# A change to a kernel

A Trainium2 kernel in raw Bass. Each change is traced through the code before it is run; then its result is given, and at the end why.

## The inputs

From the reference program:

~~~python
D_MODEL = 1024
BATCH = 1
SEQ = 1024
DEPTH = 1
DEC_BATCH = 8
DEC_SEQ = 4
PAST_LEN = 4096
PAGE_SIZE = 128
NSA_HEADS = 8
NSA_KV_HEADS = 2
NSA_GROUP = NSA_HEADS // NSA_KV_HEADS
HEAD_DIM = 64
CMP_BLOCK = 32
CMP_STRIDE = 16
CMP_HIDDEN = 2 * HEAD_DIM
SEL_BLOCK = 64
N_SEL = 16
WINDOW = 512
Q_BLOCK = 128
ROPE_THETA = 10000.0
HGRN_HEADS = 4
HGRN_DK = 128
HGRN_DV = 128
HGRN_CHUNK = 64
N_GROUPS = 4
EXPERTS_PER_GROUP = 8
N_EXPERTS = N_GROUPS * EXPERTS_PER_GROUP
TOP_K_EXPERTS = 2
D_EXPERT = 512
MOE_BLOCK = 128
NSA_WIDTH = NSA_HEADS * HEAD_DIM
KV_WIDTH = 2 * NSA_KV_HEADS * HEAD_DIM
HGRN_KW = HGRN_HEADS * HGRN_DK
HGRN_VW = HGRN_HEADS * HGRN_DV
IN_SPLITS = (NSA_WIDTH, KV_WIDTH, KV_WIDTH, KV_WIDTH, 3 * NSA_HEADS, HGRN_KW, HGRN_KW, HGRN_VW, HGRN_VW, D_MODEL, D_MODEL)
IN_WIDTH = sum(IN_SPLITS)
NORM_EPS = 1e-6
NEG = -1e9
BIG = 1e9
kernel_name = "nsa_hgrn2_hmoe_hybrid_step"
~~~

The reference program's inputs, by name, type and shape:

~~~text
x_prompt: float32 [1, 1024, 1024]
x_sample: float32 [8, 4, 1024]
cache_cmp_kv: float32 [1, 320, 128, 2, 2, 64]
cache_slc_kv: float32 [1, 320, 128, 2, 2, 64]
cache_win_kv: float32 [1, 8, 512, 2, 2, 64]
state_hgrn: float32 [1, 8, 4, 128, 128]
page_table: int32 [8, 32]
norm1: float32 [1, 1024]
w_in: float32 [1, 1024, 5400]
cmp_pe: float32 [1, 2, 32, 64]
cmp_w1: float32 [1, 2, 2048, 128]
cmp_b1: float32 [1, 2, 128]
cmp_w2: float32 [1, 2, 128, 64]
cmp_b2: float32 [1, 2, 64]
hgrn_lb_logits: float32 [2, 512]
hgrn_gnorm: float32 [1, 128]
w_proj_a: float32 [1, 512, 1024]
w_proj_b: float32 [1, 512, 1024]
w_out: float32 [1, 1024, 1024]
norm2: float32 [1, 1024]
w_router_group: float32 [1, 1024, 4]
b_router_group: float32 [1, 4]
w_router_expert: float32 [1, 4, 1024, 8]
b_router_expert: float32 [1, 4, 8]
w_exp_gate: float32 [1, 32, 1024, 512]
w_exp_up: float32 [1, 32, 1024, 512]
w_exp_down: float32 [1, 32, 512, 1024]
final_norm: float32 [1024]
~~~

## The kernel

This version passes the check below. Parts that the changes do not touch are left out, as marked.

~~~python
import math
from contextlib import ExitStack
import numpy as np
import concourse.bass as bass
from concourse import mybir
from concourse.alu_op_type import AluOpType as ALU
ACT = mybir.ActivationFunctionType
AX = mybir.AxisListType
F32 = mybir.dt.float32
I32 = mybir.dt.int32
U32 = mybir.dt.uint32
P = 128
D = 1024
KD = D // P
SEQ = 1024
NSEQ, NNEW = 8, 4
NSMP = NSEQ * NNEW
QT = SEQ // P
NT = QT + 1
TPAD = NT * P
HD = 64
HEADS, KVH, GRP = 8, 2, 4
# ... lines 23 to 30 left out
NBLK = PAST // SBLK + 1
HH, DK = 4, 128
SUB = 16
ZC = 1304
ZCH = 326
NE, NG, EPG, DE = 32, 4, 8, 512
NOVER = (2 * (SEQ + NSMP)) // (P + 1)
NB = NE + NOVER
# ... lines 39 to 47 left out
        self.arena = ctx.enter_context(nc.sbuf_tensor("arena", [P, self.words], F32))
        self.ps = ctx.enter_context(nc.psum_tensor("ps", [P, 8, 512], F32))
        self.low, self.high = 0, self.words
# ... lines 51 to 54 left out
        self.eps = self.keep(1)
    def buf(self, *shape, parts=P):
        n = math.prod(shape)
        a = self.arena[0:parts, self.low:self.low + n]
        self.low += n
        assert self.low <= self.high, (self.low, self.high)
        return shaped(a, shape)
# ... lines 62 to 66 left out
    def sem(self, name):
        group = self.sems[self.stages % 2]
        if self.taken == len(group):
            group.append(self.ctx.enter_context(self.nc.semaphore(name)))
        self.taken += 1
        return group[self.taken - 1]
# ... lines 73 to 76 left out
    def stage(self, **programs):
        for e in self.programs:
            self.programs[e].append(programs.get(e))
        self.used.append(self.sems[self.stages % 2][:self.taken])
        self.low = self.taken = 0
        self.stages += 1
# ... lines 83 to 117 left out
class Steps:
    def __init__(self, eng, sem, per=0, i=0):
        self.eng, self.sem, self.per, self.i, self.n = eng, sem, per, i, 0
    def __call__(self, ins):
        self.n += 1
        ins.then_inc(self.sem, 1)
        self.eng.wait_ge(self.sem, self.i * self.per + self.n)
    def close(self):
        assert not self.per or self.n == self.per, (self.n, self.per)
def tile(i):
    return bass.ds(i * P, P)
# ... lines 129 to 138 left out
    gain_loaded, x_loaded = k.sem("n_gain_loaded"), [k.sem(f"n_x_loaded{u}") for u in (0, 1)]
    squared, h_ready = k.sem("n_squared"), k.sem("n_h_ready")
    transposed, copied = k.sem("n_transposed"), k.sem("n_copied")
    step_sem = k.sem("n_step")
# ... lines 143 to 149 left out
    def scalar(act):
        for t in range(NT):
            act.wait_ge(x_loaded[t % 2], 16 * (t // 2 + 1))
            if t >= 2:
                act.wait_ge(transposed, t - 1)
            nc.scalar.activation(h[:, t % 2], x[:, t % 2], ACT.Square,
                                 accum_out=ss[:, t % 2, 0:1]).then_inc(squared, 1)
            if t == 0:
                act.wait_ge(eps_ready, 1)
            act.wait_ge(squared, 2 * t + 1)
            nc.scalar.activation(ss[:, t % 2, 1:2], ss[:, t % 2, 0:1], ACT.Sqrt, scale=1.0 / D, bias=k.eps
                                 ).then_inc(squared, 1)
    def vector(dve):
        step = Steps(dve, step_sem)
# ... lines 164 to 185 left out
    k.stage(sync=sync, scalar=scalar, vector=vector, tensor=tensor)
# ... lines 187 to 221 left out
    def scalar(act):
        act.sem_inc(act_copied, 1)
        for u in range(2):
            act.sem_inc(stored[u], 16)
        with act.Fori(0, rounds) as i:
            for u in range(2):
                act.wait_ge(stored[u], 16 * i + 16)
                for t in range(0, NT, 2):
                    act.wait_ge(multiplied, (2 * i + u) * NT + t + 1)
                    nc.scalar.activation(z[:, u, t], k.ps[:, bank(t), 0:width], ACT.Copy
                                         ).then_inc(act_copied, 1)
                act.wait_ge(act_copied, (2 * i + u + 1) * NA + 1)
                act.wait_ge(dve_copied, (2 * i + u + 1) * NV + 1)
                act.dma_start(out.rearrange("(t p) (c n) -> p t c n", p=P, n=width)[:, :, bass.ds(2 * i + u, 1), :]
                              .rearrange("p t o n -> p t (o n)"),
                              z[:, u]).then_inc(stored[u], 16)
        for u in range(2):
            act.wait_ge(stored[u], 16 * rounds + 16)
# ... lines 240 to 247 left out
    k.stage(sync=sync, tensor=tensor, scalar=scalar, vector=vector)
def project_columns_stage(k, hT, w, out, blocks):
    nc = k.nc
    W3 = TPAD // 3
# ... lines 252 to 277 left out
    def scalar(act):
        act.sem_inc(act_copied, 4)
        for u in range(2):
            act.sem_inc(stored[u], 16)
        with act.Fori(0, rounds) as i:
            for u in range(2):
                act.wait_ge(stored[u], 16 * i + 16)
                for g in (0, 2):
                    act.wait_ge(multiplied, (2 * i + u) * 3 + g + 1)
                    nc.scalar.activation(z[:, u, g * W3:(g + 1) * W3], k.ps[:, 3 * u + g, 0:W3], ACT.Copy
                                         ).then_inc(act_copied, 1)
                act.wait_ge(act_copied, (2 * i + u) * 2 + 6)
                act.wait_ge(dve_copied, (2 * i + u) + 3)
                act.dma_start(out[bass.ds(2 * i + u, 1)].rearrange("o p n -> (o p) n"), z[:, u]
                              ).then_inc(stored[u], 16)
        for u in range(2):
            act.wait_ge(stored[u], 16 * rounds + 16)
# ... lines 295 to 301 left out
    k.stage(sync=sync, tensor=tensor, scalar=scalar, vector=vector)
def rotary_stage(k, d, res, ident):
# ... lines 304 to 310 left out
    stored, step_sem, rows_out = k.sem("r_stored"), k.sem("r_step"), k.sem("r_rows_out")
# ... lines 312 to 316 left out
            sp.dma_start(z, d["zn"][tile(i), :]).then_inc(z_loaded, 16)
            sp.dma_start(tab, d["rope"][tile(i), :]).then_inc(z_loaded, 16)
        sp.wait_ge(stored, 32 * NT + 32)
        for src, new_p, new_s in ((d["zn"][:, 512:512 + KVW], "cmp_p", "cmp_s"), (d["slc_rows"], "slc_p", "slc_s")):
# ... lines 321 to 327 left out
    def vector(dve):
        nc.vector.memset(res["kwT"][:, 0:WINDOW], 0.0)
        nc.vector.memset(res["vw"][:, 0:WINDOW // P, :], 0.0)
        with dve.Fori(0, NT) as i:
# ... lines 332 to 337 left out
            x1, x2 = rin[:, :, 0:H2], rin[:, :, H2:HD]
# ... lines 339 to 367 left out
    def scalar(act):
        act.sem_inc(stored, 32)
        with act.Fori(0, NT) as i:
            act.wait_ge(transposed, i + 1)
            nc.scalar.activation(res["qT"][:, :, tile(i)], k.ps[:, 0].rearrange("p (j n) -> p j n", j=4), ACT.Copy
                                 ).then_inc(act_copied, 1)
            nc.scalar.activation(res["ksT"][:, tile(i)], k.ps[:, 2, 0:P], ACT.Copy).then_inc(act_copied, 1)
            nc.scalar.activation(res["kwT"][:, bass.ds(i * P + WINDOW, P)], k.ps[:, 2, P:2 * P], ACT.Copy
                                 ).then_inc(act_copied, 1)
            act.wait_ge(act_copied, 3 * i + 3)
            act.wait_ge(dve_copied, 4 * i + 8)
            act.dma_start(d["slc_rows"][tile(i), :], skv).then_inc(stored, 16)
            act.dma_start(d["win_rows"][tile(i), :], wkv).then_inc(stored, 16)
    k.stage(sync=sync, vector=vector, tensor=tensor, scalar=scalar)
class Compress:
    def __init__(self, k, d, name, halves, chunks, ident, ckT, cv):
        self.k, self.d, self.ident, self.ckT, self.cv = k, d, ident, ckT, cv
# ... lines 385 to 393 left out
        self.cubed, self.sigmoid_ready, self.hid_ready = s("cubed"), s("sigmoid_ready"), s("hid_ready")
        self.kv_summed, self.ckv_ready, self.step = s("kv_summed"), s("ckv_ready"), s("c_step")
# ... lines 396 to 398 left out
        for to, src in ((self.w1, d["cmp_w1"].rearrange("p (c j n) -> p c j n", c=2, j=16)),
                        (self.w2, d["cmp_w2"].rearrange("p (c n) -> p c n", c=2)), (self.b1, d["cmp_b1"]),
                        (self.pe, d["pe"].rearrange("p (c j) -> p c j", c=2)), (self.b2k, d["cmp_b2k"]),
                        (self.b2v, d["cmp_b2v"].partition_broadcast(P).rearrange("p o n -> p (o n)"))):
            sp.dma_start(to, src).then_inc(self.params_loaded, 16)
    def pe_start(self, pe):
        nc, ps = self.k.nc, self.k.ps
# ... lines 406 to 425 left out
        nc, ps, n = self.k.nc, self.k.ps, self.n
# ... lines 427 to 462 left out
        nc, ps, w = self.k.nc, self.k.ps, KVH * self.n
# ... lines 464 to 470 left out
    def scalar(self, act, it):
        nc = self.k.nc
        for c in range(2):
            self.copies(act, it, c, 0)
            act.wait_ge(self.cubed, it * 2 + c + 1)
            nc.scalar.activation(self.t, self.t, ACT.Sigmoid, scale=2.0 * math.sqrt(2.0 / math.pi)
                                 ).then_inc(self.sigmoid_ready, 1)
    def vector(self, dve, it):
        nc, ps, n = self.k.nc, self.k.ps, self.n
        step = Steps(dve, self.step, 6 + self.halves, it)
# ... lines 481 to 502 left out
def prompt_compress_stage(k, d, res, ident):
# ... lines 504 to 507 left out
    rows_loaded = k.sem("pc_rows_loaded")
# ... lines 509 to 517 left out
    def scalar(act):
        comp.act_start(act)
        comp.scalar(act, 0)
# ... lines 521 to 523 left out
    k.stage(sync=sync, tensor=tensor, scalar=scalar, vector=vector)
def prompt_stage(k, d, res, ident):
    assert SEQ // SBLK == NSEL
    nc, ps = k.nc, k.ps
# ... lines 528 to 541 left out
    step_sem = k.sem("p_step")
# ... lines 543 to 556 left out
    def gpsimd(pool):
        nc.gpsimd.memset(zero, 0.0).then_inc(zeroed, 1)
# ... lines 559 to 588 left out
        before = copies_before[pair.m]
# ... lines 590 to 617 left out
    def scalar(act):
        for g in range(4):
            act.sem_inc(group_copied[g], 1)
        act.sem_inc(stored, 16)
        for pair in pairs:
            with act.Fori(0, 2) as u:
                scalar_tile(act, pair, 2 * pair.m + u, 16 * pair.m + 8 * u, u)
        act.wait_ge(stored, 16 * QT + 16)
    def scalar_tile(act, pair, i, done, u):
        before = copies_before[pair.m]
        for h in range(HEADS):
            act.wait_ge(scores_read, done + h + 1)
            for br, (lo, hi, _) in enumerate(pair.cuts):
                ins = nc.scalar.activation(s[:, h % 2, lo:hi], s[:, h % 2, lo:hi], ACT.Exp, scale=ATT_SCALE,
                                           bias=nb[:, h % 2, br:br + 1], accum_out=rs[:, h % 2, br:br + 1])
            ins.then_inc(probs_ready, 1)
            for g in range(pair.groups):
# ... lines 635 to 637 left out
                bank = ps[:, 4 + g % 3]
# ... lines 639 to 646 left out
        act.dma_start(d["branches"][:, tile(i), :].rearrange("b p n -> p b n"),
                      o.rearrange("p b h n -> p b (h n)")).then_inc(stored, 16)
# ... lines 649 to 653 left out
        step = Steps(dve, step_sem, PER, i)
# ... lines 655 to 689 left out
    k.stage(sync=sync, tensor=tensor, scalar=scalar, vector=vector, gpsimd=gpsimd)
def sample_stage(k, d, res, ident):
    nc, ps = k.nc, k.ps
    R = KVH * GRP * NNEW
# ... lines 694 to 710 left out
    imp, score, top = k.buf(NBLK)[0:R], k.buf(3, NBLK)[0:R], k.buf(2, 8)[0:R]
    st = k.buf(16)[0:R]
    o = k.buf(3, P)[0:R]
    sem = lambda what: k.sem(f"s_{what}")
    consts_loaded, chunk_ready = sem("consts_loaded"), sem("chunk_ready")
    xc_loaded, xs_loaded = k.own_sem("s_xc_loaded"), k.own_sem("s_xs_loaded")
    xc_used, xs_used, small_loaded, done = sem("xc_used"), sem("xs_used"), sem("small_loaded"), sem("done")
    q_ready, pe_done, act_done, dve_step = sem("q_ready"), sem("pe_done"), sem("act_done"), sem("step")
# ... lines 719 to 724 left out
        for to, src in ((cover, d["cover"].rearrange("p (b n) -> p b n", b=2)), (same, d["same"]),
                        (forced, d["forced"].rearrange("p (b n) -> p b n", b=2)), (smask, d["smask"]),
                        (lane, d["lane8"])):
# ... lines 728 to 840 left out
    def scalar(act):
        comp.act_start(act)
        act.sem_inc(done, 1)
        with act.Fori(0, NSEQ) as b:
            comp.scalar(act, b)
            act.wait_ge(nb_ready, 3 * b + 1)
            nc.scalar.activation(p[:, 0:SCMP], p[:, 0:SCMP], ACT.Exp, scale=ATT_SCALE, bias=st[:, 1:2],
                                 accum_out=st[:, 2:3]).then_inc(act_done, 1)
# ... lines 849 to 852 left out
            nc.scalar.activation(sn[:, 0:NNEW], sn[:, 0:NNEW], ACT.Exp, scale=ATT_SCALE, bias=st[:, 4:5],
                                 accum_out=st[:, 6:7])
# ... lines 855 to 952 left out
    k.stage(sync=sync, tensor=tensor, scalar=scalar, vector=vector, gpsimd=gpsimd)
# ... lines 954 to 956 left out
        self.logits, self.lb, self.lbc = k.buf(2, HH), k.buf(HH), k.buf(HH)
        self.loaded, self.exp, self.diff = (k.sem(f"{name}_lb_{w}") for w in ("loaded", "exp", "step"))
    def sync(self, sp):
        sp.dma_start(self.logits, self.d["lb_logits"].rearrange("p (a h) -> p a h", a=2)).then_inc(self.loaded, 16)
    def scalar(self, act):
        act.wait_ge(self.diff, 1)
        self.k.nc.scalar.activation(self.lb, self.lb, ACT.Sigmoid).then_inc(self.exp, 1)
# ... lines 964 to 970 left out
def hgrn_prompt_stage(k, d, ident):
    nc, ps = k.nc, k.ps
# ... lines 973 to 976 left out
    sq, f, key, cum, ecum, qe, qh = (k.buf(HH, P) for _ in range(7))
    kh = k.buf(HH, NS, P)
    kl, klT, att, S = (k.buf(HH, P) for _ in range(4))
# ... lines 980 to 982 left out
    loaded, consts, act_done, pe_done, dve_out, step_sem, done, state_out = (
        k.sem(f"hp_{w}") for w in ("loaded", "consts_loaded", "act_done", "pe_done", "dve_out", "step", "done",
                                   "state_stored"))
# ... lines 986 to 988 left out
        for to, src in ((reset, d["reset"]), (tri, d["tri"]),
                        (gn, d["gnorm"].partition_broadcast(P).rearrange("p o n -> p (o n)"))):
# ... lines 991 to 993 left out
            sp.dma_start(hq, d["zT"][0:HH, :, tile(i)].rearrange("h p n -> p h n")).then_inc(loaded, 16)
            sp.dma_start(hf, d["zT"][HH:2 * HH, :, tile(i)].rearrange("h p n -> p h n")).then_inc(loaded, 16)
# ... lines 996 to 1000 left out
    def scalar(act):
        lower.scalar(act)
        act.sem_inc(done, 16)
        with act.Fori(0, QT) as i:
# ... lines 1005 to 1017 left out
            for h in range(HH):
                for n in range(NS):
                    m = SUB * n + SUB // 2 - 1
                    ins = nc.scalar.activation(kh[:, h, n, 0:SUB * (n + 1)], cum[:, h, 0:SUB * (n + 1)], ACT.Exp,
                                               scale=-1.0, bias=cum[:, h, m:m + 1])
# ... lines 1023 to 1028 left out
            act.dma_start(d["ob"][tile(i), :], flat(o)).then_inc(done, 16)
    A = 13
    def tensor(pe):
        with pe.Fori(0, QT) as i:
# ... lines 1033 to 1048 left out
            pe.wait_ge(act_done, A * i + 12)
# ... lines 1050 to 1054 left out
    def vector(dve):
# ... lines 1056 to 1060 left out
        with dve.Fori(0, QT) as i:
            step = Steps(dve, step_sem, 11, i)
            dve.wait_ge(done, 16 * i + 16)
            dve.wait_ge(act_done, A * i + 1)
# ... lines 1065 to 1069 left out
            dve.wait_ge(act_done, A * i + 4)
# ... lines 1071 to 1078 left out
            dve.wait_ge(act_done, A * i + 6)
            step(nc.vector.tensor_tensor(flat(qe), flat(sq), flat(ecum), ALU.mult))
            step(nc.vector.tensor_tensor(flat(qh), flat(sq), flat(qh), ALU.mult))
            dve.wait_ge(act_done, A * i + 7)
            nc.vector.tensor_tensor(flat(kl), flat(kl), flat(key), ALU.mult).then_inc(dve_out, 1)
            for h in range(HH):
                dve.wait_ge(act_done, A * i + 8 + h)
# ... lines 1086 to 1100 left out
            dve.wait_ge(act_done, A * i + 13)
# ... lines 1102 to 1106 left out
    k.stage(sync=sync, tensor=tensor, scalar=scalar, vector=vector)
def hgrn_sample_stage(k, d, ident):
    nc, ps = k.nc, k.ps
    N = NSMP
    lower = Lower(k, d, "hs")
    hq, hf, sq, f, key, cum, ecum, qe, qh, kh, kl = (k.buf(HH, N) for _ in range(11))
    v, hg, sg, o, osq = (k.buf(HH, DK)[0:N] for _ in range(5))
    klT, oT = k.buf(HH, DK)[0:N], k.buf(HH, N)
    att = k.buf(HH, N)[0:N]
    vm = k.buf(HH, NSEQ, DK)[0:N]
    S = k.buf(HH, NSEQ, DK)
    reset, tri, seqmask, gn = k.buf(HH * N), k.buf(N)[0:N], k.buf(NSEQ)[0:N], k.buf(DK)[0:N]
    ss = k.buf(3, HH)[0:N]
    loaded, act_done, pe_done, dve_out, step_sem, stored = (
        k.sem(f"hs_{w}") for w in ("loaded", "act_done", "pe_done", "dve_out", "step", "stored"))
    flat = lambda a: a.rearrange("p h n -> p (h n)")
    rows = slice(SEQ, SEQ + N)
    def sync(sp):
        lower.sync(sp)
        for to, src in ((hq, d["zT"][0:HH, :, rows].rearrange("h p n -> p h n")),
# ... lines 1127 to 1130 left out
            sp.dma_start(to, src).then_inc(loaded, 16)
        for h in range(HH):
            sp.dma_start(S[:, h], d["state"][:, h].rearrange("b p n -> p b n")).then_inc(loaded, 16)
# ... lines 1134 to 1136 left out
        sp.dma_start(d["ob"][rows, :], flat(o)).then_inc(stored, 16)
        sp.wait_ge(stored, 80)
    def scalar(act):
        lower.scalar(act)
        act.wait_ge(loaded, 192)
        nc.scalar.activation(flat(f), flat(hf), ACT.Sigmoid).then_inc(act_done, 1)
        nc.scalar.activation(flat(sq), flat(hq), ACT.Sigmoid).then_inc(act_done, 1)
        nc.scalar.activation(flat(sg), flat(hg), ACT.Sigmoid).then_inc(act_done, 1)
        act.wait_ge(dve_out, 1)
        nc.scalar.activation(flat(f), flat(f), ACT.Ln).then_inc(act_done, 1)
        act.wait_ge(dve_out, 2)
        nc.scalar.activation(flat(ecum), flat(cum), ACT.Exp).then_inc(act_done, 1)
        act.wait_ge(dve_out, 3)
        nc.scalar.activation(flat(kh), flat(qh), ACT.Exp, scale=-1.0).then_inc(act_done, 1)
        act.wait_ge(act_done, 6)
        nc.scalar.activation(flat(qh), flat(qh), ACT.Exp).then_inc(act_done, 1)
        nc.scalar.activation(flat(kl), flat(kl), ACT.Exp).then_inc(act_done, 1)
        act.wait_ge(dve_out, 8)
        nc.scalar.activation(ss[:, 1], ss[:, 0], ACT.Sqrt, scale=1.0 / DK, bias=k.eps[0:N]).then_inc(act_done, 1)
# ... lines 1156 to 1182 left out
    def vector(dve):
        lower.vector(dve)
        step = Steps(dve, step_sem)
# ... lines 1186 to 1197 left out
        nc.vector.tensor_tensor(q4, c4, c4[:, :, 1:2].broadcast_to(n4), ALU.subtract).then_inc(dve_out, 1)
        step(nc.vector.scalar_tensor_tensor(out=flat(sq), in0=flat(sq), scalar=DK ** -0.5, in1=flat(hq),
                                            op0=ALU.mult, op1=ALU.mult))
        dve.wait_ge(act_done, 8)
        step(nc.vector.tensor_tensor(flat(qe), flat(sq), flat(ecum), ALU.mult))
        step(nc.vector.tensor_tensor(flat(qh), flat(sq), flat(qh), ALU.mult))
        nc.vector.tensor_tensor(flat(kh), flat(kh), flat(key), ALU.mult).then_inc(dve_out, 1)
        nc.vector.tensor_tensor(flat(kl), flat(kl), flat(key), ALU.mult).then_inc(dve_out, 1)
        for h in range(HH):
            ins = nc.vector.tensor_tensor(vm[:, h], bc(v[:, h], 1, NSEQ),
                                          seqmask.unsqueeze(2).broadcast_to([N, NSEQ, DK]), ALU.mult)
# ... lines 1209 to 1213 left out
        nc.vector.tensor_copy(flat(oT), ps[:, 2, 0:HH * N]).then_inc(dve_out, 1)
# ... lines 1215 to 1217 left out
        nc.vector.tensor_reduce(ss[:, 0], osq, AX.X, ALU.add).then_inc(dve_out, 1)
        for h in range(HH):
            dve.wait_ge(pe_done, 4 + h)
            last = ecum[:, h].rearrange("p (b t) -> p b t", t=NNEW)[:, :, NNEW - 1:NNEW]
            step(nc.vector.tensor_tensor(S[:, h], S[:, h], last.broadcast_to([P, NSEQ, DK]), ALU.mult))
            for half in range(2):
                g = S[:, h, 4 * half:4 * half + 4].rearrange("p b n -> p (b n)")
                ins = nc.vector.tensor_tensor(g, g, ps[:, 4 + 2 * (h % 2) + half], ALU.add)
            ins.then_inc(states, 1)
        step(nc.vector.tensor_tensor(flat(sg), flat(sg), flat(hg), ALU.mult))
        step(nc.vector.tensor_tensor(sg, sg, bc(gn, 1, HH), ALU.mult))
        dve.wait_ge(act_done, 9)
        step(nc.vector.reciprocal(ss[:, 2], ss[:, 1]))
        step(nc.vector.tensor_tensor(o, o, ss[:, 2].unsqueeze(2).broadcast_to([N, HH, DK]), ALU.mult))
        dve.wait_ge(states, HH)
        nc.vector.tensor_tensor(flat(o), flat(o), flat(sg), ALU.mult).then_inc(dve_out, 2)
# ... lines 1234 to 1374 stand in the diff
            step(nc.vector.tensor_reduce(e8, sel.rearrange("p g e -> p e g"), AX.X, ALU.add))
            k.pin(dve)
# ... lines 1377 to 1394 stand in the diff
    hot, a, rank, cnt = k.buf(2, NT, NE), k.buf(NT, NE), k.buf(NT, NE), k.buf(NE)
    tmp, r, lim = k.buf(2, NT, NE), k.buf(2, NT), k.buf(EPG)
    more, upto, start, one = k.buf(NE), k.buf(NE), k.buf(NE), k.buf(NE)
    cmp_e, cmp_r, cmp_b = k.buf(NE, 8), k.buf(2, NT, 8), k.buf(NOVER, NE)
    rb, blk, alt, scat = k.buf(2, NT), k.buf(2, NT), k.buf(2, NT), k.buf(2, NT)
    tbl, fill, token = k.buf(NB + 2), k.buf((NB + 1)), k.buf(NT)
    base = k.buf(NT + 1, NE)
    scat_i = k.buf(2, NT)
    consts, step_sem, pe_done, prefix_ready, filled, table = (
        k.sem(f"d_{w}") for w in ("consts_loaded", "step", "pe_done", "hot_ready", "filled", "dest_ready"))
    scattered = k.own_sem("d_scattered")
    def sync(sp):
        for to, src in ((iota, d["iota"][:, 0:NE]), (valid, d["valid"]), (before, d["before"]), (lim, d["limits"]),
                        (tbl, d["block_ids"]), (token, d["token_ids"])):
            sp.dma_start(to if to is not token else to.bitcast(I32), src).then_inc(consts, 16)
        sp.wait_ge(table, 1)
        sp.dma_start(d["source"].rearrange("(p n) o -> p (n o)", p=P), fill.bitcast(I32)).then_inc(filled, 16)
    def gpsimd(pool):
        pool.wait_ge(filled, 16)
        pool.wait_ge(table, 2)
        for t in range(NT):
            parts = P if t < QT else NSMP
            for n in range(2):
                nc.gpsimd.indirect_dma_start(
                    d["source"], bass.IndirectOffsetOnAxis(ap=scat_i[0:parts, n, t:t + 1].bitcast(I32), axis=0),
                    token[0:parts, t:t + 1].bitcast(I32), None).then_inc(scattered, 16)
        pool.wait_ge(scattered, 16 * 2 * NT)
    def tensor(pe):
        pe.wait_ge(prefix_ready, 1)
        flat = a.rearrange("p t e -> p (t e)")
        nc.tensor.matmul(ps[:, 0, 0:NT * NE], before, flat, start=True, stop=True)
        nc.tensor.matmul(ps[:, 1, 0:NT * NE], ones, flat, start=True, stop=True).then_inc(pe_done, 1)
    def vector(dve):
        step = Steps(dve, step_sem)
# ... lines 1429 to 1485 left out
        step(nc.vector.scalar_tensor_tensor(out=r, in0=rb, scalar=-float(P), in1=r, op0=ALU.mult, op1=ALU.add))
        step(nc.vector.scalar_tensor_tensor(out=alt, in0=blk, scalar=float(P), in1=r, op0=ALU.mult, op1=ALU.add))
        step(nc.vector.scalar_tensor_tensor(out=scat, in0=r, scalar=float(NB + 1), in1=blk, op0=ALU.mult,
                                            op1=ALU.add))
# ... lines 1490 to 1494 left out
    k.stage(sync=sync, tensor=tensor, vector=vector, gpsimd=gpsimd)
def experts_stage(k, d, ident, blocks):
    nc, ps = k.nc, k.ps
# ... lines 1498 to 1501 left out
    src, index = k.buf(NB + 1), k.buf(2)
# ... lines 1503 to 1506 left out
    x_loaded = [k.own_sem(f"e_x_loaded{u}") for u in (0, 1)]
# ... lines 1508 to 1512 left out
    step_sem = k.sem("e_step")
    def rounds(eng):
        return eng.value_load(blocks[0:1, NB:NB + 1].bitcast(I32), min_val=NE // 2, max_val=NB // 2)
    def sync(sp):
        sp.dma_start(src.bitcast(I32), d["source"].rearrange("(p n) o -> p (n o)", p=P)).then_inc(src_loaded, 16)
# ... lines 1518 to 1527 left out
    def gpsimd(pool):
        pool.wait_ge(src_loaded, 16)
        def fetch(u, column, n):
# ... lines 1531 to 1536 left out
            ).then_inc(x_loaded[u], 16)
# ... lines 1538 to 1545 left out
    def turn(pe, u, i, n):
        pe.wait_ge(x_loaded[u], 16 * i + 16)
        pe.wait_ge(act_xT, n + 1)
        pe.wait_ge(dve_xT, n + 1)
        for c in range(KD):
            ins = nc.tensor.transpose(ps[:, c // 4, c % 4 * P:(c % 4 + 1) * P], x[:, u, c:D:KD], ident)
        ins.then_inc(x_turned, 1)
    def tensor(pe):
        pe.sem_inc(up_used, 2)
        pe.sem_inc(down_used, 2)
        pe.sem_inc(x_turned, 2)
# ... lines 1557 to 1582 left out
    def scalar(act):
        act.sem_inc(act_xT, 1)
        act.sem_inc(act_y, 1)
        for u in range(2):
            act.sem_inc(stored[u], 16)
        def copy_x(u, n):
            act.wait_ge(x_turned, n + 3)
            nc.scalar.activation(xT[:, u, 0:4].rearrange("p c n -> p (c n)"), ps[:, 0], ACT.Copy).then_inc(act_xT, 1)
# ... lines 1591 to 1628 left out
    k.stage(sync=sync, tensor=tensor, scalar=scalar, vector=vector, gpsimd=gpsimd)
def combine_stage(k, d, route, gather):
    nc = k.nc
    g = k.buf(D)
    x2, y1, y2, gates, st, index = k.buf(2, D), k.buf(2, D), k.buf(2, D), k.buf(2, 2), k.buf(2, 4), k.buf(2, 2)
    gain, x_loaded, rows = k.sem("f_gain_loaded"), [k.sem(f"f_x_loaded{u}") for u in (0, 1)], \
        [k.own_sem(f"f_rows_loaded{u}") for u in (0, 1)]
    index_ready, step_sem, summed, rooted = (k.sem(f"f_{w}") for w in ("index_ready", "step", "summed", "rooted"))
# ... lines 1637 to 1643 left out
    def gpsimd(pool):
        for t in range(NT):
            if t >= 2:
                pool.wait_ge(stored[t % 2], 16 * (t // 2))
            for n, to in enumerate((y1, y2)):
                nc.gpsimd.indirect_dma_start(
                    to[:, t % 2], None, d["yb"],
                    bass.IndirectOffsetOnAxis(ap=gather[:, n, t:t + 1].bitcast(I32), axis=0)
                ).then_inc(rows[t % 2], 16)
    def scalar(act):
        for t in range(NT):
            u = t % 2
            act.wait_ge(summed, t + 1)
            nc.scalar.activation(y1[:, u], x2[:, u], ACT.Square, accum_out=st[:, u, 0:1]).then_inc(rooted, 1)
            act.wait_ge(rooted, 2 * t + 1)
            nc.scalar.activation(st[:, u, 1:2], st[:, u, 0:1], ACT.Sqrt, scale=1.0 / D, bias=k.eps
                                 ).then_inc(rooted, 1)
            act.wait_ge(y_ready, t + 1)
            act.dma_start(d["y"][t * P:(t + 1) * P, :], y2[:, u]).then_inc(stored[u], 16)
        for u in range(2):
            act.wait_ge(stored[u], 16 * ((NT + 1 - u) // 2))
    def vector(dve):
        step = Steps(dve, step_sem)
# ... lines 1667 to 1679 left out
    k.stage(sync=sync, scalar=scalar, vector=vector, gpsimd=gpsimd)
def build(nc, d, upto=99):
    with ExitStack() as ctx:
        k = Kernel(nc, ctx)
        ident = k.keep(P)
        route, gather, blocks = k.keep(NT, 4), k.keep(2, NT), k.keep(NB + 2)
# ... lines 1686 to 1721 left out
def shape_constants(np):
# ... lines 1723 to 1759 left out
    return {
# ... lines 1761 to 1764 left out
        "iota": np.tile(np.arange(NB, dtype=f), (P, 1)), "limits": np.tile(P * np.arange(1, 9, dtype=f), (P, 1)),
# ... lines 1766 to 1770 left out
def laid_out(inputs, np):
# ... lines 1772 to 1784 left out
    router = np.concatenate([a["w_router_group"][0], a["w_router_expert"][0].transpose(1, 0, 2).reshape(D, NE)], 1)
# ... lines 1786 to 1826 left out
~~~

## The check

Each version is built for the chip and then run in the instruction-level simulator with its race detector on. The run must end, and the outputs must be finite and agree with the reference within bounds. A version can fail by a data race, a semaphore race, a deadlock, NaN or inf, wrong values, a read of memory that it has not written, or a refusal by the build. The simulator fills memory that was never written with NaN and refuses most reads of bytes that still belong to an earlier tile.

## Change 1, to the kernel above

~~~diff
--- before.py
+++ after.py
@@ -1234,141 +1234,236 @@
     k.stage(sync=sync, tensor=tensor, scalar=scalar, vector=vector)
 def merge_stage(k, d, ident, route):
     nc, ps = k.nc, k.ps
-    wa, wb, wo = k.buf(4, D), k.buf(4, D), k.buf(KD, D)
-    wr, br_, g2, iota = k.buf(KD, NG + NE), k.buf(NG + NE), k.buf(D), k.buf(NE)
-    bo, ob, gz, gs = k.buf(3, 512), k.buf(512), k.buf(24), k.buf(24)
-    m, x = k.buf(2 * KD, P), k.buf(D)
-    oa, t3 = k.buf(512), k.buf(3, 512)
-    oaT, obT, mg, tmp = k.buf(4, P), k.buf(4, P), k.buf(KD, P), k.buf(KD * P)
-    x2, h2, sq, h2T = k.buf(D), k.buf(D), k.buf(D), k.buf(KD, P)
+    W3 = TPAD // 3
+    assert NT % 3 == 0 and NT % 2 == 1
+    oT, mT = k.buf(2, 4, TPAD), k.buf(KD, TPAD)
+    wo, wr, br_, g2, iota = k.buf(KD, D), k.buf(KD, NG + NE), k.buf(NG + NE), k.buf(D), k.buf(NE)
+    low = k.low
+    bo, ob, oa, t3, gates = k.buf(3, 3, 512), k.buf(3, 512), k.buf(3, 512), k.buf(3, 3, 512), k.buf(NT, 24)
+    k.low = low
+    x, x2, h2, sq, h2T = k.buf(D), k.buf(D), k.buf(D), k.buf(D), k.buf(KD, P)
+    mg = k.buf(2, KD, P)
+    w, m, tmp = k.buf(2, 2, 4, P), k.buf(2, 2, TPAD), k.buf(2, 2, W3)
     lg, sel = k.buf(NG + NE), k.buf(NG, EPG)
     g8, e8, top, idx, idf = k.buf(8), k.buf(8), k.buf(2, 8), k.buf(2, 8), k.buf(2, 8)
     st, hot = k.buf(16), k.buf(NG)
-    weights, loaded, padded = k.sem("m_weights_loaded"), k.sem("m_loaded"), k.sem("m_pads_zeroed")
-    act_done, pe_done, dve_out, step_sem, done = (k.sem(f"m_{w}") for w in
-                                                  ("act_done", "pe_done", "dve_out", "step", "done"))
-    A, B, C = 8, 5, 8
+    sem = lambda what: k.sem(f"m_{what}")
+    weights, padded, gates_loaded, gates_ready = (sem(n) for n in ("weights_loaded", "pads_zeroed", "gates_loaded",
+                                                                   "gates_ready"))
+    rows_loaded, rows_turned = [sem(f"rows_loaded{u}") for u in range(3)], [sem(f"rows_turned{u}") for u in range(3)]
+    oa_ready, transposed = sem("oa_ready"), sem("transposed")
+    block_loaded = [sem(f"block_loaded{u}") for u in range(2)]
+    sigmoid_ready, products_ready, merged = sem("sigmoid_ready"), sem("products_ready"), sem("merged")
+    mg_ready, projected, x_loaded, x2_ready = sem("mg_ready"), sem("projected"), sem("x_loaded"), sem("x2_ready")
+    squared, root_ready, h2_ready, h2_turned = sem("squared"), sem("root_ready"), sem("h2_ready"), sem("h2_turned")
+    h2T_ready, logits_ready, logits_read = sem("h2T_ready"), sem("logits_ready"), sem("logits_read")
+    group_max, group_exp, two_max, two_exp = sem("group_max"), sem("group_exp"), sem("two_max"), sem("two_exp")
+    x2_stored, h2_stored = sem("x2_stored"), sem("h2_stored")
+    sum_step, merge_step, norm_step, route_step = sem("sum_step"), sem("merge_step"), sem("norm_step"), sem("route_step")
     def sync(sp):
-        for to, src in ((wa, d["w_pa"].rearrange("p (c n) -> p c n", c=4)),
-                        (wb, d["w_pb"].rearrange("p (c n) -> p c n", c=4)),
-                        (wo, d["w_out"].rearrange("p (c n) -> p c n", c=KD)),
+        pad = slice(SEQ + NSMP, TPAD)
+        for n in range(3):
+            sp.dma_start(d["branches"][n, pad, :], d["x_all"][pad, 0:512]).then_inc(padded, 16)
+        sp.dma_start(d["ob"][pad, :], d["x_all"][pad, 0:512]).then_inc(padded, 16)
+        sp.dma_start(gates, d["zn"].rearrange("(t p) c -> p t c", p=P)[:, :, ZC - 24:ZC]).then_inc(gates_loaded, 16)
+        sp.wait_ge(padded, 64)
+        with sp.Fori(0, NT // 3) as i:
+            for u in range(3):
+                sp.wait_ge(rows_turned[u], i + 1)
+                t = tile(3 * i + u)
+                sp.dma_start(bo[:, u], d["branches"][:, t, :].rearrange("b p n -> p b n")
+                             ).then_inc(rows_loaded[u], 16)
+                sp.dma_start(ob[:, u], d["ob"][t, :]).then_inc(rows_loaded[u], 16)
+        with sp.Fori(0, KD // 2) as i:
+            for u in range(2):
+                b = 2 * i + u
+                sp.wait_ge(merged, 3 * b + 3)
+                for n, name in enumerate(("w_pa", "w_pb")):
+                    sp.dma_start(w[:, u, n], d[name].rearrange("p (c n) -> p c n", c=4)[:, :, tile(b)]
+                                 ).then_inc(block_loaded[u], 16)
+                sp.dma_start(m[:, u], d["zT"][2 * HH:24].rearrange("(s b) p n -> b p s n", s=2)[bass.ds(b, 1)]
+                             .rearrange("o p s n -> (o p) s n")).then_inc(block_loaded[u], 16)
+        sp.sem_inc(x2_stored, 16)
+        sp.sem_inc(h2_stored, 16)
+        with sp.Fori(0, NT) as t:
+            sp.wait_ge(x2_ready, t + 2)
+            sp.dma_start(x, d["x_all"][tile(t), :]).then_inc(x_loaded, 16)
+            sp.wait_ge(x2_ready, t + 3)
+            sp.dma_start(d["x2"][tile(t), :], x2).then_inc(x2_stored, 16)
+            sp.wait_ge(h2_ready, t + 1)
+            sp.dma_start(d["h2"][tile(t), :], h2).then_inc(h2_stored, 16)
+        sp.wait_ge(x2_stored, 16 * NT + 16)
+        sp.wait_ge(h2_stored, 16 * NT + 16)
+    def gpsimd(pool):
+        pool.wait_ge(merged, 3 * KD + 6)
+        def stage(t, u):
+            pool.wait_ge(projected, 2 * t + 2)
+            nc.gpsimd.tensor_copy(mg[:, u], mT[:, :, tile(t)]).then_inc(mg_ready, 1)
+        with pool.Fori(0, NT // 2) as i:
+            for u in range(2):
+                stage(2 * i + u, u)
+        stage(NT - 1, 0)
+    def scalar(act):
+        for to, src in ((wo, d["w_out"].rearrange("p (c n) -> p c n", c=KD)),
                         (wr, d["w_router"].rearrange("p (c n) -> p c n", c=KD)),
                         (br_, d["b_router"].partition_broadcast(P).rearrange("p o n -> p (o n)")),
                         (g2, d["norm2"].partition_broadcast(P).rearrange("p o n -> p (o n)")),
                         (iota, d["iota"][:, 0:NE])):
-            sp.dma_start(to, src).then_inc(weights, 16)
-        pad = slice(SEQ + NSMP, TPAD)
-        for n in range(3):
-            sp.dma_start(d["branches"][n, pad, :], d["x_all"][pad, 0:512]).then_inc(padded, 16)
-        sp.dma_start(d["ob"][pad, :], d["x_all"][pad, 0:512]).then_inc(padded, 16)
-        sp.wait_ge(padded, 64)
-        with sp.Fori(0, NT) as i:
-            sp.wait_ge(done, 32 * i + 32)
-            for to, src in ((bo, d["branches"][:, tile(i), :].rearrange("b p n -> p b n")), (ob, d["ob"][tile(i), :]),
-                            (gz, d["zn"][tile(i), ZC - 24:ZC]),
-                            (m, d["zT"][2 * HH:24, :, tile(i)].rearrange("h p n -> p h n")),
-                            (x, d["x_all"][tile(i), :])):
-                sp.dma_start(to, src).then_inc(loaded, 16)
-    def scalar(act):
-        act.sem_inc(done, 32)
-        with act.Fori(0, NT) as i:
-            act.wait_ge(loaded, 80 * i + 80)
-            nc.scalar.activation(gs, gz, ACT.Sigmoid).then_inc(act_done, 1)
-            mf = m.rearrange("p c n -> p (c n)")
-            nc.scalar.activation(mf, mf, ACT.Sigmoid).then_inc(act_done, 1)
-            act.wait_ge(pe_done, B * i + 1)
-            nc.scalar.activation(oaT.rearrange("p c n -> p (c n)"), ps[:, 0], ACT.Copy)
-            nc.scalar.activation(obT.rearrange("p c n -> p (c n)"), ps[:, 1], ACT.Copy).then_inc(act_done, 1)
-            act.wait_ge(dve_out, C * i + 3)
-            nc.scalar.activation(sq, x2, ACT.Square, accum_out=st[:, 0:1]).then_inc(act_done, 1)
-            act.dma_start(d["x2"][tile(i), :], x2).then_inc(done, 16)
-            act.wait_ge(act_done, A * i + 4)
-            nc.scalar.activation(st[:, 1:2], st[:, 0:1], ACT.Sqrt, scale=1.0 / D, bias=k.eps).then_inc(act_done, 1)
-            act.wait_ge(pe_done, B * i + 4)
-            nc.scalar.activation(h2T[:, 0:4].rearrange("p c n -> p (c n)"), ps[:, 0], ACT.Copy).then_inc(act_done, 1)
-            act.wait_ge(dve_out, C * i + 6)
+            act.dma_start(to, src).then_inc(weights, 16)
+        for u in range(3):
+            act.sem_inc(rows_turned[u], 1)
+        act.wait_ge(gates_loaded, 16)
+        nc.scalar.activation(gates, gates, ACT.Sigmoid).then_inc(gates_ready, 1)
+        with act.Fori(0, NT // 3) as i:
+            for u in range(3):
+                t = 3 * i + u
+                act.wait_ge(transposed, t + 1)
+                for n in range(2):
+                    ins = nc.scalar.activation(oT[:, n, :, tile(t)], ps[:, 2 * u + n].rearrange("p (c n) -> p c n", c=4),
+                                               ACT.Copy)
+                ins.then_inc(rows_turned[u], 1)
+        with act.Fori(0, KD // 2) as i:
+            for u in range(2):
+                act.wait_ge(block_loaded[u], 48 * i + 48)
+                mf = m[:, u].rearrange("p s n -> p (s n)")
+                nc.scalar.activation(mf, mf, ACT.Sigmoid).then_inc(sigmoid_ready, 1)
+        act.sem_inc(h2T_ready, 1)
+        def norm(t):
+            act.wait_ge(x2_ready, t + 3)
+            nc.scalar.activation(sq, x2, ACT.Square, accum_out=st[:, 0:1]).then_inc(squared, 1)
+            act.wait_ge(squared, t + 1)
+            nc.scalar.activation(st[:, 1:2], st[:, 0:1], ACT.Sqrt, scale=1.0 / D, bias=k.eps).then_inc(root_ready, 1)
+            act.wait_ge(h2_turned, t + 2)
+            for n in range(2):
+                ins = nc.scalar.activation(h2T[:, 4 * n:4 * n + 4].rearrange("p c n -> p (c n)"), ps[:, n], ACT.Copy)
+            ins.then_inc(h2T_ready, 1)
+        def router(t):
+            act.wait_ge(group_max, t + 1)
             nc.scalar.activation(hot, lg[:, 0:NG], ACT.Exp, bias=st[:, 3:4], accum_out=st[:, 4:5]
-                                 ).then_inc(act_done, 1)
-            act.wait_ge(dve_out, C * i + 7)
-            nc.scalar.activation(st[:, 5:6], top[:, 1, 1:2], ACT.Exp, bias=st[:, 6:7]).then_inc(act_done, 1)
-            act.wait_ge(dve_out, C * i + 8)
-            act.dma_start(d["h2"][tile(i), :], h2).then_inc(done, 16)
-        act.wait_ge(done, 32 * NT + 32)
+                                 ).then_inc(group_exp, 1)
+            act.wait_ge(two_max, t + 1)
+            nc.scalar.activation(st[:, 5:6], top[:, 1, 1:2], ACT.Exp, bias=st[:, 6:7]).then_inc(two_exp, 1)
+        norm(0)
+        with act.Fori(0, NT - 1) as t:
+            norm(t + 1)
+            router(t)
+        router(NT - 1)
     def tensor(pe):
-        pe.wait_ge(weights, 112)
-        with pe.Fori(0, NT) as i:
-            pe.wait_ge(dve_out, C * i + 1)
-            for c in range(4):
-                nc.tensor.transpose(ps[:, 0, c * P:(c + 1) * P], oa[:, c * P:(c + 1) * P], ident)
-                ins = nc.tensor.transpose(ps[:, 1, c * P:(c + 1) * P], ob[:, c * P:(c + 1) * P], ident)
-            ins.then_inc(pe_done, 1)
-            pe.wait_ge(act_done, A * i + 3)
-            for b in range(KD):
-                for w, o, bank in ((wa, oaT, 2), (wb, obT, 4)):
-                    for c in range(4):
-                        ins = nc.tensor.matmul(ps[:, bank + b // 4, b % 4 * P:(b % 4 + 1) * P],
-                                               w[:, c, b * P:(b + 1) * P], o[:, c], start=(c == 0), stop=(c == 3))
-            ins.then_inc(pe_done, 1)
-            pe.wait_ge(dve_out, C * i + 2)
-            for half in range(2):
-                for c in range(KD):
-                    ins = nc.tensor.matmul(ps[:, 6 + half], mg[:, c], wo[:, c, half * 512:(half + 1) * 512],
-                                           start=(c == 0), stop=(c == KD - 1))
-            ins.then_inc(pe_done, 1)
-            pe.wait_ge(dve_out, C * i + 4)
+        with pe.Fori(0, NT // 3) as i:
+            for u in range(3):
+                pe.wait_ge(oa_ready, 3 * i + u + 1)
+                for c in range(4):
+                    nc.tensor.transpose(ps[:, 2 * u, c * P:(c + 1) * P], oa[:, u, c * P:(c + 1) * P], ident)
+                    ins = nc.tensor.transpose(ps[:, 2 * u + 1, c * P:(c + 1) * P], ob[:, u, c * P:(c + 1) * P], ident)
+                ins.then_inc(transposed, 1)
+        for u in range(3):
+            pe.wait_ge(rows_turned[u], NT // 3 + 1)
+        with pe.Fori(0, KD // 2) as i:
+            for u in range(2):
+                pe.wait_ge(block_loaded[u], 48 * i + 48)
+                for g in range(3):
+                    pe.wait_ge(merged, 3 * (2 * i + u) + g + 4)
+                    for n in range(2):
+                        for c in range(4):
+                            ins = nc.tensor.matmul(ps[:, 2 * g + n, 0:W3], w[:, u, n, c],
+                                                   oT[:, n, c, g * W3:(g + 1) * W3], start=(c == 0), stop=(c == 3))
+                    ins.then_inc(products_ready, 1)
+        pe.wait_ge(weights, 80)
+        pe.sem_inc(projected, 4)
+        pe.sem_inc(h2_turned, 1)
+        def project(t, u, half):
+            if half == 0:
+                pe.wait_ge(mg_ready, t + 1)
+                pe.wait_ge(x2_ready, t + 1)
+            for c in range(KD):
+                ins = nc.tensor.matmul(ps[:, 4 + 2 * u + half], mg[:, u, c], wo[:, c, half * 512:(half + 1) * 512],
+                                       start=(c == 0), stop=(c == KD - 1))
+            ins.then_inc(projected, 1)
+        def turn(t):
+            pe.wait_ge(h2_ready, t + 1)
+            pe.wait_ge(h2T_ready, t + 1)
             for c in range(KD):
                 ins = nc.tensor.transpose(ps[:, c // 4, c % 4 * P:(c % 4 + 1) * P], h2[:, c * P:(c + 1) * P], ident)
-            ins.then_inc(pe_done, 1)
-            pe.wait_ge(act_done, A * i + 6)
-            pe.wait_ge(dve_out, C * i + 5)
+            ins.then_inc(h2_turned, 1)
+        def logits(t):
+            pe.wait_ge(h2T_ready, t + 2)
+            pe.wait_ge(logits_read, t + 1)
             for c in range(KD):
                 ins = nc.tensor.matmul(ps[:, 2, 0:NG + NE], h2T[:, c], wr[:, c], start=(c == 0), stop=(c == KD - 1))
-            ins.then_inc(pe_done, 1)
+            ins.then_inc(logits_ready, 1)
+        for half in range(2):
+            project(0, 0, half)
+        with pe.Fori(0, NT // 2) as i:
+            for u in range(2):
+                t = 2 * i + u
+                project(t + 1, 1 - u, 0)
+                turn(t)
+                project(t + 1, 1 - u, 1)
+                logits(t)
+        turn(NT - 1)
+        logits(NT - 1)
     def vector(dve):
-        dve.wait_ge(weights, 112)
-        with dve.Fori(0, NT) as i:
-            step = Steps(dve, step_sem, 20, i)
-            dve.wait_ge(done, 32 * i + 32)
-            dve.wait_ge(loaded, 80 * i + 80)
-            dve.wait_ge(act_done, A * i + 1)
-            for n in range(3):
-                gate = gs.rearrange("p (h n) -> p h n", n=3)[:, :, n:n + 1].broadcast_to([P, HEADS, HD])
-                ins = nc.vector.tensor_tensor(t3[:, n].rearrange("p (h n) -> p h n", h=HEADS),
-                                              bo[:, n].rearrange("p (h n) -> p h n", h=HEADS), gate, ALU.mult)
-            step(ins)
-            step(nc.vector.tensor_tensor(t3[:, 0], t3[:, 0], t3[:, 1], ALU.add))
-            nc.vector.tensor_tensor(oa, t3[:, 0], t3[:, 2], ALU.add).then_inc(dve_out, 1)
-            dve.wait_ge(pe_done, B * i + 2)
-            dve.wait_ge(act_done, A * i + 2)
-            mf, gf = m.rearrange("p c n -> p (c n)"), mg.rearrange("p c n -> p (c n)")
-            for n in range(2):
-                c = slice(512 * n, 512 * n + 512)
-                nc.vector.tensor_tensor(gf[:, c], ps[:, 2 + n], mf[:, c], ALU.mult)
-                ins = nc.vector.tensor_tensor(tmp[:, c], ps[:, 4 + n], mf[:, D + 512 * n:D + 512 * n + 512], ALU.mult)
-            step(ins)
-            nc.vector.tensor_tensor(gf, gf, tmp, ALU.add).then_inc(dve_out, 1)
-            dve.wait_ge(pe_done, B * i + 3)
-            for n in range(2):
-                c = slice(512 * n, 512 * n + 512)
-                ins = nc.vector.tensor_tensor(x2[:, c], ps[:, 6 + n], x[:, c], ALU.add)
-            ins.then_inc(dve_out, 1)
-            dve.wait_ge(act_done, A * i + 5)
+        dve.wait_ge(gates_ready, 1)
+        with dve.Fori(0, NT // 3) as i:
+            step = Steps(dve, sum_step, 6, i)
+            for u in range(3):
+                dve.wait_ge(rows_loaded[u], 32 * i + 32)
+                g = gates[:, bass.ds(3 * i + u, 1), :].rearrange("p o (h n) -> p (o h) n", n=3)
+                for n in range(3):
+                    ins = nc.vector.tensor_tensor(t3[:, u, n].rearrange("p (h n) -> p h n", h=HEADS),
+                                                  bo[:, u, n].rearrange("p (h n) -> p h n", h=HEADS),
+                                                  g[:, :, n:n + 1].broadcast_to([P, HEADS, HD]), ALU.mult)
+                step(ins)
+                step(nc.vector.tensor_tensor(t3[:, u, 0], t3[:, u, 0], t3[:, u, 1], ALU.add))
+                nc.vector.tensor_tensor(oa[:, u], t3[:, u, 0], t3[:, u, 2], ALU.add).then_inc(oa_ready, 1)
+            step.close()
+        dve.sem_inc(merged, 6)
+        with dve.Fori(0, KD // 2) as i:
+            step = Steps(dve, merge_step, 6, i)
+            for u in range(2):
+                b = 2 * i + u
+                dve.wait_ge(sigmoid_ready, b + 1)
+                for g in range(3):
+                    c = slice(g * W3, (g + 1) * W3)
+                    dve.wait_ge(products_ready, 3 * b + g + 1)
+                    for n in range(2):
+                        ins = nc.vector.tensor_tensor(tmp[:, g % 2, n], ps[:, 2 * g + n, 0:W3], m[:, u, n, c], ALU.mult)
+                    step(ins)
+                    nc.vector.tensor_tensor(mT[:, bass.ds(b, 1), c], tmp[:, g % 2, 0:1], tmp[:, g % 2, 1:2], ALU.add
+                                            ).then_inc(merged, 1)
+            step.close()
+        dve.wait_ge(weights, 80)
+        dve.sem_inc(x2_ready, 2)
+        dve.sem_inc(logits_read, 1)
+        def norm(t, u):
+            step = Steps(dve, norm_step, 1, t)
+            dve.wait_ge(x_loaded, 16 * t + 16)
+            dve.wait_ge(x2_stored, 16 * t + 16)
+            for half in range(2):
+                c = slice(512 * half, 512 * half + 512)
+                dve.wait_ge(projected, 2 * t + 5 + half)
+                ins = nc.vector.tensor_tensor(x2[:, c], ps[:, 4 + 2 * u + half], x[:, c], ALU.add)
+            ins.then_inc(x2_ready, 1)
+            dve.wait_ge(root_ready, t + 1)
             step(nc.vector.reciprocal(st[:, 2:3], st[:, 1:2]))
+            dve.wait_ge(h2_stored, 16 * t + 16)
+            dve.wait_ge(h2_turned, t + 1)
             nc.vector.scalar_tensor_tensor(out=h2, in0=x2, scalar=st[:, 2:3], in1=g2, op0=ALU.mult, op1=ALU.mult
-                                           ).then_inc(dve_out, 1)
-            dve.wait_ge(pe_done, B * i + 4)
-            nc.vector.tensor_copy(h2T[:, 4:8].rearrange("p c n -> p (c n)"), ps[:, 1]).then_inc(dve_out, 1)
-            dve.wait_ge(pe_done, B * i + 5)
+                                           ).then_inc(h2_ready, 1)
+        def router(t):
+            step = Steps(dve, route_step, 15, t)
+            dve.wait_ge(logits_ready, t + 1)
             step(nc.vector.memset(g8, -3e38))
-            step(nc.vector.tensor_tensor(lg, ps[:, 2, 0:NG + NE], br_, ALU.add))
+            nc.vector.tensor_tensor(lg, ps[:, 2, 0:NG + NE], br_, ALU.add).then_inc(logits_read, 1)
+            dve.wait_ge(logits_read, t + 2)
             step(nc.vector.tensor_copy(g8[:, 0:NG], lg[:, 0:NG]))
             k.pin(dve)
             step(nc.vector.max(top[:, 0], g8))
             k.pin(dve)
             step(nc.vector.max_index(idx[:, 0].bitcast(U32), top[:, 0], g8))
-            nc.vector.tensor_scalar(st[:, 3:4], top[:, 0, 0:1], -1.0, None, ALU.mult).then_inc(dve_out, 1)
+            nc.vector.tensor_scalar(st[:, 3:4], top[:, 0, 0:1], -1.0, None, ALU.mult).then_inc(group_max, 1)
             step(nc.vector.tensor_copy(idf[:, 0], idx[:, 0].bitcast(U32)))
-            dve.wait_ge(act_done, A * i + 7)
+            dve.wait_ge(group_exp, t + 1)
             step(nc.vector.tensor_scalar(hot, iota[:, 0:NG], idf[:, 0, 0:1], None, ALU.is_equal))
             step(nc.vector.tensor_tensor(sel, lg[:, NG:].rearrange("p (g e) -> p g e", g=NG),
                                          hot.unsqueeze(2).broadcast_to([P, NG, EPG]), ALU.mult))
@@ -1377,18 +1472,24 @@
             step(nc.vector.max(top[:, 1], e8))
             k.pin(dve)
             step(nc.vector.max_index(idx[:, 1].bitcast(U32), top[:, 1], e8))
-            nc.vector.tensor_scalar(st[:, 6:7], top[:, 1, 0:1], -1.0, None, ALU.mult).then_inc(dve_out, 1)
+            nc.vector.tensor_scalar(st[:, 6:7], top[:, 1, 0:1], -1.0, None, ALU.mult).then_inc(two_max, 1)
             step(nc.vector.tensor_copy(idf[:, 1], idx[:, 1].bitcast(U32)))
-            dve.wait_ge(act_done, A * i + 8)
+            dve.wait_ge(two_exp, t + 1)
             step(nc.vector.scalar_tensor_tensor(out=st[:, 7:8], in0=st[:, 5:6], scalar=1.0, in1=st[:, 4:5],
                                                 op0=ALU.add, op1=ALU.mult))
             step(nc.vector.reciprocal(st[:, 10:11], st[:, 7:8]))
             step(nc.vector.tensor_tensor(st[:, 11:12], st[:, 10:11], st[:, 5:6], ALU.mult))
             step(nc.vector.scalar_tensor_tensor(out=st[:, 8:10], in0=idf[:, 0, 0:1].broadcast_to([P, 2]),
                                                 scalar=float(EPG), in1=idf[:, 1, 0:2], op0=ALU.mult, op1=ALU.add))
-            nc.vector.tensor_copy(route[:, bass.ds(i, 1), :], st[:, 8:12].unsqueeze(1)).then_inc(dve_out, 1)
+            nc.vector.tensor_copy(route[:, bass.ds(t, 1), :], st[:, 8:12].unsqueeze(1))
             step.close()
-    k.stage(sync=sync, tensor=tensor, scalar=scalar, vector=vector)
+        norm(0, 0)
+        with dve.Fori(0, NT // 2) as i:
+            for u in range(2):
+                norm(2 * i + u + 1, 1 - u)
+                router(2 * i + u)
+        router(NT - 1)
+    k.stage(sync=sync, tensor=tensor, scalar=scalar, vector=vector, gpsimd=gpsimd)
 def dispatch_stage(k, d, route, gather, blocks):
     nc, ps = k.nc, k.ps
     iota, valid, before, ones = k.buf(NE), k.buf(NT), k.buf(P), k.buf(P)
~~~

### Trace

1. Hunks in diff order.
- Buffers: `wa`, `wb` and the per-tile set go; `oT`, `mT`, a row set (`bo, ob, oa, t3, gates`) and, after `k.low = low`, a second set (`x` … `hot`) over the same words come in. About 25 semaphores replace the `m_*` counters.
- `sync`: pads, gates, row loop (3 slots), block loop (2 slots: `w`, `m`), tile loop (`x`, stores).
- `gpsimd`: new, copies `mT` into `mg`.
- `scalar`: weight loads, gate sigmoid, `oT` copies, `m` sigmoid, `norm`, `router`.
- `tensor`: transposes in banks 0-5, block products in banks 0-5, `project` in banks 4-7, `turn` in banks 0-1, `logits` in bank 2.
- `vector`: sums, merge, `norm`, `router`. Second hunk: router tail counters, loop order, and `gpsimd` in `k.stage`.

2. Space. Common part: `oT` 9216, `mT` 9216, `wo` 8192, `wr` 288, `br_` 36, `g2` 1024, `iota` 32, together 28004 words. The row set is 12504 words and the second set 15512, so the peak is 43516 words, 174064 bytes. That is well below roughly 208 KiB. The kept buffers and `self.words` are in left-out lines, so the exact limit stays open.

3. Overlay, in words from `low`.
- Row set: `bo` 0-4608, `ob` 4608-6144, `oa` 6144-7680, `t3` 7680-12288, `gates` 12288-12504.
- Second set: `x` 0-1024, `x2` to 2048, `h2` to 3072, `sq` to 4096, `h2T` to 5120, `mg` 5120-7168, `w` 7168-9216, `m` 9216-13824, `tmp` 13824-15360.
- `oa[:, 2]` is 6144+1024 = 7168 to 7680. `w[:, 0, 0]` is 7168 to 7680. They are the same words.
- `m[:, 0]` is 9216-11520 and `m[:, 1]` 11520-13824; `t3[:, 2]` is 10752-12288. These reuses need ordering.

4. Row loop. `rows_turned[u]` starts at 1. Sync waits `rows_turned[u] >= i + 1`: i=0 needs 1, i=1 needs 2 (tile u copied), i=2 needs 3 (tile 3+u copied). Reloading `bo` and `ob` follows the copy of the slot's earlier tile. DVE rewrites `oa[:, u]` only after `rows_loaded[u]` reaches 32i+32, which follows that turn. PE writes banks 2u and 2u+1 after `oa_ready` 3i+u+1, with the same chain behind it. Inside the loop the slots are ordered. `sum_step` has 2×3 = 6 steps, matching the constant.

5. Leaving the row loop on sync: what is known? The last wait is `rows_turned[2] >= 3`, the initial 1 plus tiles 2 and 5. Tile 8, also in slot 2, is not covered; sync has just issued its loads. The next wait is `sp.wait_ge(merged, 3 * b + 3)`, with b=0 giving 3. `merged` first rises by `dve.sem_inc(merged, 6)`, straight after DVE's sum loop, so both b=0 (3) and b=1 (6) pass then.

6. Does `merged` 6 imply that PE has read `oa[:, 2]`? DVE's last instruction of the loop is `nc.vector.tensor_tensor(oa[:, u], ...).then_inc(oa_ready, 1)` for tile 8. PE then waits `oa_ready` >= 9 and transposes `oa[:, 2, ...]` into bank 4. DVE waits for neither `transposed` nor `rows_turned` before the increment. PE's own `pe.wait_ge(rows_turned[u], NT // 3 + 1)`, value 4, protects PE's later matmuls, but signals nothing to sync. So sync may issue `sp.dma_start(w[:, u, n], ...)` for u=0, n=0 into words 7168-7680 while PE reads tile 8's `oa` from those words. No semaphore path runs from that PE read to the DMA write: an unordered write after read.

7. Does the DVE increment at least cover DVE's own last add? `step` waits for the first add on `t3[:, 2, 0]`, but the final add, which reads `t3[:, 2, 0]` and `t3[:, 2, 2]` and writes `oa[:, 2]`, has no wait behind it. The Trainium skill's PSUM page separates engine instructions from sequencer instructions: a semaphore operation on the sequencer waits only for dispatch of prior work, not completion. So `sem_inc(merged, 6)` can fire with the add in flight. The `w[:, 0, 0]` load then also meets the DVE write of `oa[:, 2]`, and `m[:, 0]` (to 11520) meets its read of `t3[:, 2, 0]` at 10752-11264. This is a second face of the same gap.

8. `gates` under `m[:, 1]`: its last reader is the `t3` product of tile 8, followed by `step(ins)`. That wait completes before `sem_inc`, so this overlap closes.

9. Block loop. PE waits `merged` >= 3b+g+4: b=0 needs 4, 5, 6 (all met); b=1, g=0 needs 7, block 0's first third. Banks 2g and 2g+1 are then free. The `w` and `m` reload for b=2 needs 9, all of block 0 merged, after both PE products and the sigmoid; b=7 needs 24, all of block 5. `block_loaded[u]` gains 48 per block. `merge_step` has 6 steps. `tmp[:, g % 2]` is rewritten only after intervening steps. W3 = 384 fp32 fits one bank.

10. Pool waits `merged` >= 30 = 6+24, so all of `mT` is complete. Both copy operands are in SBUF, legal for GpSimd. `mg` starts at 5120, over `ob` and `oa`; every product came after PE waited for `rows_turned` 4, so the transposes and row work are over. Tiles 0 and 1 need `projected` 2 and 4, supplied by PE's initial 4; t=2 needs 6, project 0 finished. t=8 needs 18, project 6 finished, the last user of its slot.

11. Pipeline. `project(t)` waits `x2_ready` >= t+1 with an initial 2, so t=2 needs 3, the read of banks 4-5 for tile 0. DVE's `projected` threshold is 2t+5+half: 5 and 6 for t=0, 21 and 22 for t=8, equal to 4 plus the matmul groups. `turn(1)` comes after `logits(0)`, so ACT's `h2T` rewrite at `h2_turned` >= 3 follows the reads. `logits` waits `logits_read` 1 first, then 2. DVE's `norm(1)` needs projected 8, issued by PE before `logits(0)`, so no cycle appears.

12. Router steps: memset, copy, max, index, copy, hot, sel, reduce, max, index, copy, then four arithmetic steps, 15 in all. ACT runs `norm(t+1)` before `router(t)`, as DVE does. `x2` is rewritten after `x2_stored` and the previous `root_ready`; `h2` after `h2_stored` and `h2_turned`. Closed.

13. Weighing. The late pipeline counts hold. The fault met first is at the hand-over between overlaid sets: the DMA into `w[:, 0, 0]` has no ordering against PE's transposes of `oa[:, 2]` for tile 8, with DVE's final add likewise exposed. The missing order exists on every schedule, and a race detector should name it before wrong values matter. The forecast is a data race in SBUF.

Verdict before the run: it fails with a data race (chance of passing: 5 in 100).

### Result

The version failed with a data race.

~~~text
RaceCondition: Single-core race (core 0)
WRITE(arena) without proper synchronization with prior op WRITE(arena) which is DVE instruction #2052, but this WRITE is only synchronized with DVE instructions through #2051. The current op is SDMA packets on HWDGE queue of SP (qSPDynamicHW) engines 0,1,2,3,4,5,6,7,8,9,10,11,12,13,14,15 (#214 on engine 0).
Prior Instruction I-7403 : DVE TensorTensor wait:S[m_sum_step]>=R[DVE_tmp_7400] out=[dt.float32@arena_set+35172:[[53120, 128], [1, 512]]] in=[dt.float32@arena_set+38756:[[53120, 128], [1, 512]], dt.float32@arena_set+39780:[[53120, 128], [1, 512]]] op=AluOpType.add  update:S[p_group_turned3]++1
Current Instruction I-399 :  SP DMACopy out=[dt.float32@arena_set+35172:[[53120, 128], [128, 4], [1, 128]], R64[SP_bcreg0_lo:SP_bcreg0_hi]] in=[dt.float32@in_w_pa_set:R[SP_tmp_397][[1024, 512], [1, 1], [1, 128]], R64[SP_bcreg0_lo:SP_bcreg0_hi]] queue=qSPDynamicHW mode=Copy oob_is_err=True cce_op=AluOpType.bypass single_packet=False ant_dge_precooked=False  update:S[p_group_copied1]+=16
~~~

## Trying a fix

Steps 5 to 7 found it: I-399, SP's load of `w[:, 0, 0]`, and I-7403, DVE's add into `oa[:, 2]`, both start at arena 35172. Inputs 38756 and 39780 are `t3[:, 2, 0]` and `t3[:, 2, 2]`; #2051 is the preceding stepped add. SP needs the final row turns before reloading.

~~~diff
--- before.py
+++ after.py
@@ -1275,4 +1275,6 @@
                              ).then_inc(rows_loaded[u], 16)
                 sp.dma_start(ob[:, u], d["ob"][t, :]).then_inc(rows_loaded[u], 16)
+        for u in range(3):
+            sp.wait_ge(rows_turned[u], NT // 3 + 1)
         with sp.Fori(0, KD // 2) as i:
             for u in range(2):
~~~

Each `rows_turned[u]` reaches 4 only after ACT copied tiles 6, 7 and 8, which follows PE's transposes and DVE's `oa_ready` adds. Both the `w` write and the `m` write over `t3` are then ordered behind every row reader and writer. SP has issued all row loads before waiting, so no cycle arises, and no count or buffer changes. The remaining risk is a later fault that the early stop hid; the pipeline counts recounted above hold. Chance of passing: 88 in 100.

The patched version failed with a data race.

~~~text
RaceCondition: Single-core race (core 0)
WRITE(arena) without proper synchronization with prior op READ(arena) which is DVE instruction #2061, but this WRITE is only synchronized with DVE instructions through #2060.
Prior Instruction I-7464 : DVE TensorTensor out=[dt.float32@arena_set:R[DVE_tmp_7469][[53120, 128], [1, 384]]] in=[dt.float32@arena_set+41828:[[53120, 128], [1, 384]], dt.float32@arena_set+42212:[[53120, 128], [1, 384]]] op=AluOpType.add  update:S[p_out_read]++1
Current Instruction I-7479 : DVE TensorTensor wait:S[p_out_summed]>=R[DVE_tmp_7476] out=[dt.float32@arena_set+41828:[[53120, 128], [1, 384]]] in=[dt.float32@ps_set:[[4096, 128], [1, 384]], dt.float32@arena_set+39524:[[53120, 128], [1, 384]]] op=AluOpType.mult 
~~~

### A second try, on top of the first

The first race is gone; its cause was right, and a second fault that it hid now shows. Address 41828 is `tmp[:, 0, 0]`: 13824 words past the second set's start, as 37220 is `m`. I-7464 reads both halves of `tmp[:, 0]`; I-7479 rewrites the first, with input 39524, `m[:, 1, 0]`, so u=1, g=0, n=0. The add is block u=0's g=2. `tmp[:, g % 2]` runs 0, 1, 0 and then 0 again, so each block boundary repeats a slot. The last step covers only the products, #2060; the add, #2061, raises `merged` without a DVE wait. Inside a block, the g=1 step covers the g=0 add. A repair must keep one stepped pair between reuses. Selecting by `(u + g) % 2` gives 0, 1, 0, 1, 0, 1 per round, without another wait.

~~~diff
--- before.py
+++ after.py
@@ -1430,7 +1430,7 @@
                     dve.wait_ge(products_ready, 3 * b + g + 1)
                     for n in range(2):
-                        ins = nc.vector.tensor_tensor(tmp[:, g % 2, n], ps[:, 2 * g + n, 0:W3], m[:, u, n, c], ALU.mult)
+                        ins = nc.vector.tensor_tensor(tmp[:, (u + g) % 2, n], ps[:, 2 * g + n, 0:W3], m[:, u, n, c], ALU.mult)
                     step(ins)
-                    nc.vector.tensor_tensor(mT[:, bass.ds(b, 1), c], tmp[:, g % 2, 0:1], tmp[:, g % 2, 1:2], ALU.add
+                    nc.vector.tensor_tensor(mT[:, bass.ds(b, 1), c], tmp[:, (u + g) % 2, 0:1], tmp[:, (u + g) % 2, 1:2], ALU.add
                                             ).then_inc(merged, 1)
             step.close()
~~~

Slots now alternate over all 24 thirds, also across loop rounds, since a round has six. Before a slot is rewritten, DVE has waited for the other slot's products, which come after the slot's earlier add. `merge_step` stays at 6, and no space changes. In the tile loop, `norm(1)` is ordered after `norm(0)` through `h2_ready` and `x_loaded`, and the router's steps cover later reuses. A further hidden fault in the late pipeline is the main doubt. Chance of passing: 86 in 100.

The patched version passed the check.

The run passed with both patches together; the wait alone removed only the first race, the slots were not run without the wait, and the patched version was not run on a chip. Both reported races are gone. SP's block loads give up their overlap with the last row turns, and already waiting on `rows_turned[2]` would do. "A repair must keep one stepped pair between reuses" is false: a DVE wait on `merged` would also order them. In "as 37220 is `m`", `m` starts 9216 words into the set, not 13824.

## Why change 1 failed

The deciding rule is in the Trainium skill's PSUM page: a sequencer instruction waits for dispatch of earlier work, not completion. So `dve.sem_inc(merged, 6)` does not vouch for DVE's last add. It does not vouch for PE's transposes of tiles 6 to 8 either, since DVE never waits for them. Before the change `oa` and the weights had words of their own, so no weight load could meet a row buffer.

The second fault has its own rule: the checker orders a DVE write behind an earlier DVE read only where a wait or an explicit drain covers that read. `step(ins)` covers the products and what DVE ran before them, so each add is covered one third later. Without a further wait or drain, a slot may return after one other slot, not in the next third. Before the change `tmp` was written once per tile, and the stepped reciprocal and router work stood between two uses.

A chip has no ordering for the first pair either, so `oa` or `w` could be corrupted; whether the DMA wins there is not run. The second pair is two instructions in DVE's in-order queue. Nothing run here shows a chip rewriting `tmp` before the add has read it, so the slot patch may remove only the checker's objection.

The trace in hindsight. Step 7 decided it: `sem_inc(merged, 6)` can fire with the add in flight, and the first message names that write pair. Steps 6 and 13 put PE's transposes first; that pair is a real gap but was not the one reported.

Step 9 is false: "`tmp[:, g % 2]` is rewritten only after intervening steps". No step stands between one block's g=2 add and the next block's g=0 product in the same slot. PE's wait for that product covers only the earlier block's g=0 merge. The checker objected to this once the first race was gone, and the patched version alternates the slots.

Step 1 miscounts: "About 25 semaphores" should be 38, counting each slot of `rows_loaded`, `rows_turned` and `block_loaded`.

The arena row is 53120 words, and the build got past `assert self.low <= self.high` in `buf`. That settles the limit left open in step 2: the peak of 43516 fits.

To carry over. When buffers are overlaid within one stage, compute which words coincide. Then require that the semaphore releasing the new writer follows completion of the last instruction of every engine on the old bytes, since a bare `sem_inc` follows only dispatch. For rotating slots, write out the slot sequence across the boundary of the enclosing loop as well: an odd inner count with a parity index uses one slot twice in a row.
